# Filler matmuls on the tensor engine ahead of the first input projections and ahead of the last down projection

A Trainium2 kernel in raw Bass, reviewed for correctness before it was run.

## The reference

~~~python
import jax, jax.numpy as jnp
from jax import lax
import numpy as np
D_MODEL = 1024
BATCH = 1
SEQ = 1024
DEPTH = 1
DEC_BATCH = 8
DEC_SEQ = 16
PAST_LEN = 256
CHUNK = 64
HGRN_BLOCK = CHUNK // 4
A_HEADS = 4
A_DK = 128
A_DV = 128
A_WIDTH = A_HEADS * A_DV
B_WIDTH = D_MODEL // 2
CONV_W = 3
D_FF = 2816
N_IN = 4 * A_WIDTH + 3 * B_WIDTH
EPS = 1e-6
kernel_name = 'hybrid_hgrn2_shortconv_convffn_stream_step'
def rmsnorm(x, g):
    xf = x.astype(jnp.float32)
    y = xf * lax.rsqrt(jnp.mean(xf * xf, axis=-1, keepdims=True) + EPS)
    return (y * g.astype(jnp.float32)).astype(x.dtype)
def causal_dwconv(u, buf, w):
    L = u.shape[1]
    full = jnp.concatenate([buf.astype(u.dtype), u], axis=1)
    y = full[:, 0:L] * w[0]
    for k in range(1, CONV_W):
        y = y + full[:, k:k + L] * w[k]
    return y, full[:, -(CONV_W - 1):]
def hgrn_lower_bounds(lb_logits):
    p = jax.nn.softmax(lb_logits.astype(jnp.float32), axis=0)
    g = jnp.cumsum(p, axis=0)
    return g - g[0:1]
def hgrn_block(S, q, k, v, logf):
    L = q.shape[1]
    b = jnp.cumsum(logf, axis=1)
    o_inter = jnp.einsum('blhk,bhkv->blhv', q * jnp.exp(b), S)
    causal = (jnp.arange(L)[:, None] >= jnp.arange(L)[None, :])[None, :, :, None, None]
    decay = jnp.exp(jnp.where(causal, b[:, :, None] - b[:, None, :], -jnp.inf))
    A = jnp.einsum('btshk,bthk->btsh', decay * k[:, None], q)
    o_intra = jnp.einsum('btsh,bshv->bthv', A, v)
    b_last = b[:, -1]
    kd = k * jnp.exp(b_last[:, None] - b)
    S_new = jnp.exp(b_last)[..., None] * S + jnp.einsum('blhk,blhv->bhkv', kd, v)
    return S_new, o_inter + o_intra
def hgrn_scan(S0, q, k, v, logf):
    B, T = q.shape[:2]
    nb = T // HGRN_BLOCK
    def to_blocks(a):
        return a.reshape(B, nb, HGRN_BLOCK, *a.shape[2:]).swapaxes(0, 1)
    def step(S, blk):
        return hgrn_block(S, *blk)
    S, o = lax.scan(step, S0, (to_blocks(q), to_blocks(k), to_blocks(v), to_blocks(logf)))
    return S, o.swapaxes(0, 1).reshape(B, T, *o.shape[3:])
def token_mixer(h, S0, conv_buf, lb, w_in, a_norm, w_pa, conv_w, w_pb, w_bgate, w_o):
    B, L, _ = h.shape
    a, bw = A_WIDTH, B_WIDTH
    q, f, i, g, bg, cg, xv = jnp.split(h @ w_in, [a, 2 * a, 3 * a, 4 * a, 4 * a + bw, 4 * a + 2 * bw], axis=-1)
    shp = (B, L, A_HEADS, A_DK)
    qa = jax.nn.silu(q.astype(jnp.float32)).reshape(shp)
    z = f.astype(jnp.float32).reshape(shp)
    lbh = lb.reshape(A_HEADS, A_DK)
    logf = jnp.logaddexp(jnp.log(lbh), jnp.log1p(-lbh) + jax.nn.log_sigmoid(z))
    ka = (1.0 - lbh) * jax.nn.sigmoid(-z)
    va = i.astype(jnp.float32).reshape(B, L, A_HEADS, A_DV)
    S0 = S0.astype(jnp.float32)
    if L > CHUNK:
        S, o = hgrn_scan(S0, qa, ka, va, logf)
    else:
        S, o = hgrn_block(S0, qa, ka, va, logf)
    o = rmsnorm(o, a_norm) * jax.nn.silu(g.astype(jnp.float32).reshape(B, L, A_HEADS, A_DV))
    y_a = o.reshape(B, L, A_WIDTH).astype(h.dtype) @ w_pa
    u, new_buf = causal_dwconv(cg * xv, conv_buf, conv_w)
    y_b = (bg * u) @ w_pb
    ga, gb = jnp.split(jax.nn.sigmoid(h @ w_bgate), 2, axis=-1)
    return (ga * y_a + gb * y_b) @ w_o, S, new_buf
def conv_ffn(h, buf, w_up, conv_w, w_down):
    gate, val = jnp.split(h @ w_up, 2, axis=-1)
    gate, new_buf = causal_dwconv(gate, buf, conv_w)
    return (jax.nn.silu(gate) * val) @ w_down, new_buf
def trunk(x, c, S_in, cb_in, fb_in, lbs, params):
    (w_ada, b_ada, g_pre_mix, g_post_mix, g_pre_ffn, g_post_ffn, w_in, a_norm, w_pa,
     conv_w, w_pb, w_bgate, w_o, w_up, ffn_conv_w, w_down) = params
    cs = jax.nn.silu(c)
    new_S, new_cb, new_fb = [], [], []
    for l in range(DEPTH):
        ada = cs @ w_ada[l] + b_ada[l]
        sh1, sc1, gt1, sh2, sc2, gt2 = jnp.split(ada[:, None, :], 6, axis=-1)
        h = rmsnorm(x, g_pre_mix[l]) * (1.0 + sc1) + sh1
        m, S, cb = token_mixer(h, S_in[l], cb_in[l], lbs[l], w_in[l], a_norm[l], w_pa[l],
                               conv_w[l], w_pb[l], w_bgate[l], w_o[l])
        x = x + gt1 * rmsnorm(m, g_post_mix[l])
        h = rmsnorm(x, g_pre_ffn[l]) * (1.0 + sc2) + sh2
        ff, fb = conv_ffn(h, fb_in[l], w_up[l], ffn_conv_w[l], w_down[l])
        x = x + gt2 * rmsnorm(ff, g_post_ffn[l])
        new_S.append(S)
        new_cb.append(cb)
        new_fb.append(fb)
    return x, jnp.stack(new_S).astype(x.dtype), jnp.stack(new_cb), jnp.stack(new_fb)
def setup_inputs(seed: int = 0) -> dict:
    key = jax.random.key(seed)
    ks = jax.random.split(key, 32)
    D = D_MODEL
    def nrm(k, shape, scale):
        return jax.random.normal(k, shape, jnp.float32) * scale
    return {
        'x_prompt': nrm(ks[0], (BATCH, SEQ, D), 1.0),
        'x_sample': nrm(ks[1], (DEC_BATCH, DEC_SEQ, D), 1.0),
        'state_hgrn': nrm(ks[2], (DEPTH, DEC_BATCH, A_HEADS, A_DK, A_DV), 0.5),
        'state_conv': nrm(ks[3], (DEPTH, DEC_BATCH, CONV_W - 1, B_WIDTH), 1.0),
        'state_ffn_conv': nrm(ks[4], (DEPTH, DEC_BATCH, CONV_W - 1, D_FF), 1.0),
        'c_prompt': nrm(ks[5], (BATCH, D), 1.0),
        'c_sample': nrm(ks[6], (DEC_BATCH, D), 1.0),
        'w_ada': nrm(ks[7], (DEPTH, D, 6 * D), 0.5 * D ** -0.5),
        'b_ada': nrm(ks[8], (DEPTH, 6 * D), 0.02),
        'g_pre_mix': 1.0 + nrm(ks[9], (DEPTH, D), 0.05),
        'g_post_mix': 1.0 + nrm(ks[10], (DEPTH, D), 0.05),
        'g_pre_ffn': 1.0 + nrm(ks[11], (DEPTH, D), 0.05),
        'g_post_ffn': 1.0 + nrm(ks[12], (DEPTH, D), 0.05),
        'w_in': nrm(ks[13], (DEPTH, D, N_IN), D ** -0.5),
        'hgrn_lb_logits': nrm(ks[14], (DEPTH, A_WIDTH), 1.0),
        'hgrn_norm': 1.0 + nrm(ks[15], (DEPTH, A_DV), 0.05),
        'w_pa': nrm(ks[16], (DEPTH, A_WIDTH, D), A_WIDTH ** -0.5),
        'conv_w': nrm(ks[17], (DEPTH, CONV_W, B_WIDTH), CONV_W ** -0.5),
        'w_pb': nrm(ks[18], (DEPTH, B_WIDTH, D), B_WIDTH ** -0.5),
        'w_bgate': nrm(ks[19], (DEPTH, D, 2 * D), D ** -0.5),
        'w_o': nrm(ks[20], (DEPTH, D, D), D ** -0.5),
        'w_up': nrm(ks[21], (DEPTH, D, 2 * D_FF), D ** -0.5),
        'ffn_conv_w': nrm(ks[22], (DEPTH, CONV_W, D_FF), CONV_W ** -0.5),
        'w_down': nrm(ks[23], (DEPTH, D_FF, D), D_FF ** -0.5),
    }
def reference(x_prompt, x_sample, state_hgrn, state_conv, state_ffn_conv, c_prompt, c_sample,
              w_ada, b_ada, g_pre_mix, g_post_mix, g_pre_ffn, g_post_ffn, w_in, hgrn_lb_logits,
              hgrn_norm, w_pa, conv_w, w_pb, w_bgate, w_o, w_up, ffn_conv_w, w_down):
    params = (w_ada, b_ada, g_pre_mix, g_post_mix, g_pre_ffn, g_post_ffn, w_in, hgrn_norm, w_pa,
              conv_w, w_pb, w_bgate, w_o, w_up, ffn_conv_w, w_down)
    lbs = hgrn_lower_bounds(hgrn_lb_logits)
    B = x_prompt.shape[0]
    dt = x_prompt.dtype
    S0 = jnp.zeros((DEPTH, B, A_HEADS, A_DK, A_DV), jnp.float32)
    cb0 = jnp.zeros((DEPTH, B, CONV_W - 1, B_WIDTH), dt)
    fb0 = jnp.zeros((DEPTH, B, CONV_W - 1, D_FF), dt)
    y_prompt, s_hgrn_p, s_conv_p, s_ffn_p = trunk(x_prompt, c_prompt, S0, cb0, fb0, lbs, params)
    y_sample, s_hgrn_s, s_conv_s, s_ffn_s = trunk(x_sample, c_sample, state_hgrn, state_conv,
                                                  state_ffn_conv, lbs, params)
    return (y_prompt, y_sample, s_hgrn_p, s_conv_p, s_ffn_p, s_hgrn_s, s_conv_s, s_ffn_s)
_drawn_inputs = setup_inputs
def setup_inputs(seed=0):
    import zlib
    import numpy as np
    out = dict(_drawn_inputs(seed))
    spreads = {}
    factors = {'state_hgrn': 8.0, 'g_post_mix': 3.64, 'g_post_ffn': 4.1, 'hgrn_norm': 5.395}
    for name, (base, spread) in spreads.items():
        noise = np.random.default_rng([zlib.crc32(name.encode()), seed]).standard_normal(out[name].shape)
        drawn = base * np.exp(spread * noise) if base else spread * noise
        out[name] = __import__('jax').numpy.asarray(drawn.astype(out[name].dtype))
    for name, factor in factors.items():
        out[name] = (out[name] * factor).astype(out[name].dtype)
    return out
~~~

## The kernel before

This version passed the check below.

Parts that the change does not touch are left out, as marked.

~~~python
from contextlib import ExitStack
import concourse.bass as bass
from concourse import mybir
P = 128
F32 = mybir.dt.float32
F32R = mybir.dt.float32r
U32 = mybir.dt.uint32
ALU = mybir.AluOpType
ACT = mybir.ActivationFunctionType
NEG_HUGE = -3.0e38
LN_FLOOR = 2.0 ** -63
EPS = 1e-6
class Link:
    def __init__(self, eng, sem, base=0):
        self.eng, self.sem, self.base, self.n = eng, sem, base, 0
    def __call__(self, ins):
        self.n += 1
        ins.then_inc(self.sem, 1)
        self.eng.wait_ge(self.sem, self.base + self.n)
def build_trunk(nc, io):
    NP_, D = io["x_prompt"].shape[1:]
    NB, LS = io["x_sample"].shape[:2]
    DFF = io["w_down"].shape[1]
    AW = io["w_pa"].shape[1]
    BW = io["w_pb"].shape[1]
    H = AW // P
    T = NP_ + NB * LS
    KD = D // P
    KF = DFF // P
    KB = BW // P
    NT = T // P
    NPT = NP_ // P
    NG, G = 3, T // 3
    C = NB + 1
    HALF = D // 2
    assert NB * LS == P and G <= 512 and io["state_hgrn"].shape[0] == 1 and KF % 2 == 0
    assert NG * G == T and 2 * G <= NP_ < 3 * G and H == KB == 4 and H * P == 512
    REST = NP_ - 2 * G
    w_in, w_bgate, w_up = io["w_in"][0], io["w_bgate"][0], io["w_up"][0]
    gate_scratch = nc.dram_tensor("gate_rows_scratch", (2, C, D), F32, kind="Internal").ap()
    kfv_scratch = nc.dram_tensor("k_logf_v_scratch", (3, P, H, T), F32, kind="Internal").ap()
    x1_scratch = nc.dram_tensor("x_after_mixer_scratch", (T, D), F32, kind="Internal").ap()
    top = ExitStack()
    sems, kept, parts = {}, {}, [1]
    def sem(name):
        if name.startswith(("ws_", "late_")):
            if name not in kept:
                kept[name] = nc.alloc_semaphore(name)
            return kept[name]
        if name not in sems:
            sems[name] = nc.alloc_semaphore(f"{name}_part{parts[0]}")
# ... lines 52 to 60 left out
    def sb(ctx, name, shape, dt=F32, side="left"):
        return ctx.enter_context(nc.sbuf_tensor(name, shape, dt, side=side))
    def pb(ctx, name, shape):
        return ctx.enter_context(nc.psum_tensor(name, shape, F32))
    def f32(ap):
        return ap.bitcast(F32)
    PASSES = ((0, 0), (0, 1), (1, 0))
    SLOTS = 2
    def give_slots(eng, names):
        for name in names:
            eng.sem_inc(sem(name), SLOTS)
    def pairs(eng, count, body):
        with eng.Fori(0, count // 2, 1) as i:
            for s in range(2):
                body(i, s)
# ... lines 76 to 78 left out
    class WeightStream:
# ... lines 80 to 86 left out
            if raw is None:
                raw = self.raw[:, s, 0:k * P].rearrange("p (k m) -> p k m", m=P)
            hold(sp, self.name + "_lo", u * 2 + (s + 1))
            sp.dma_start(raw, src.rearrange("(k p) m -> p k m", p=P)).then_inc(sem(f"{self.name}_in{s}"), 16)
        def split(self, pool, u, s, k, raw=None):
            if raw is None:
                raw = self.raw[:, s, :k * P].rearrange("p (k m) -> p k m", m=P)
            hi, lo = (self.halves[:, s, n, :k * P].rearrange("p (k m) -> p k m", m=P) for n in range(2))
            pool.wait_ge(sem(f"{self.name}_in{s}"), u * 16 + 16)
            pool.wait_ge(sem(self.name + "_mm"), u * (2 * NG) + (s + 1) * NG)
            pool.tensor_tensor(hi, raw, ones[:, 0:1].unsqueeze(1).to_broadcast([P, k, P]), ALU.mult) \
                .then_inc(sem(self.name + "_hi"), 1)
            pool.wait_ge(sem(self.name + "_hi"), u * 2 + (s + 1))
            pool.tensor_tensor(lo, raw, f32(hi), ALU.subtract).then_inc(sem(self.name + "_lo"), 1)
        def high(self, act, u, s, k):
            raw, hi = self.raw[:, s, :k * P], self.halves[:, s, 0, :k * P]
            act.wait_ge(sem(f"{self.name}_in{s}"), u * 16 + 16)
            act.wait_ge(sem(self.name + "_mm"), u * (2 * NG) + (s + 1) * NG)
            act.activation(hi, raw, ACT.Copy).then_inc(sem(self.name + "_hi"), 1)
        def low(self, pool, u, s, k):
            pool.wait_ge(sem(self.name + "_hi"), u * 2 + (s + 1))
            pool.tensor_tensor(self.halves[:, s, 1, :k * P], self.raw[:, s, :k * P], f32(self.halves[:, s, 0, :k * P]),
                               ALU.subtract).then_inc(sem(self.name + "_lo"), 1)
        def product(self, pe, u, s, k, moving, bank, between=None):
            pe.wait_ge(sem(self.name + "_lo"), u * 2 + (s + 3))
            for g in range(NG):
                out, free, value = bank(g)
                pe.wait_ge(sem(free), value)
                for j, (a, b) in enumerate(PASSES):
                    for kt in range(k):
                        last = pe.matmul(out[:, 0:G], self.halves[:, s, a, kt * P:(kt + 1) * P],
                                         moving[:, b, kt, g * G:(g + 1) * G],
                                         start=(j == 0 and kt == 0), stop=(j == 2 and kt == k - 1))
                    if j == 2:
                        last.then_inc(sem(self.name + "_mm"), 1)
                    if between is not None:
                        between(g * 3 + j)
        def arrived(self, eng, u, s, g=NG - 1):
            eng.wait_ge(sem(self.name + "_mm"), u * (2 * NG) + (s * NG + SLOTS * NG + g + 1))
    def groups(ps):
        return ps[:, :, 0:G]
    def by_group(ap):
        return ap.rearrange("p (g t) -> p g t", t=G)
    with top:
        ident = sb(top, "ident", [P, P])
        ones = sb(top, "ones", [P, P])
        eps = sb(top, "eps", [P, 1])
        cols = sb(top, "param_cols", [P, 6 * P])
        scale1 = sb(top, "scale1", [P, KD, C])
        shift1 = sb(top, "shift1", [P, KD, C])
        scale2 = sb(top, "scale2", [P, KD, C])
        shift2 = sb(top, "shift2", [P, KD, C])
        log_bounds = sb(top, "log_lower_bounds", [P, 2, H])
        log_lb, log_1mlb = log_bounds[:, 0, :], log_bounds[:, 1, :]
        new_conv = sb(top, "new_conv", [P, 2 * NB * KB + 2 * KB])
        new_ffn = sb(top, "new_ffn", [P, 2 * NB * KF + 2 * KF])
        before_h = ExitStack()
        wada_first = sb(before_h, "w_ada_first", [P, KD, 2 * D])
        before_h.close()
        h = sb(top, "h", [P, 2, KD, T], F32R)
        Q = sb(top, "q", [P, H, T], side="right")
        M = sb(top, "middle", [P, KD, T])
        def two_slots(ps, name, u, s):
            return lambda g: (ps[s][:, g, :], f"{name}_pfree{s}", u + 1)
        def modulate(dve, name, u, s, pT, full, scale, shift, sample=False):
            t = u * 2 + s
            buf = full[:, s % full.shape[1], :].rearrange("p (k t) -> p k t", t=P)
            src = pT.rearrange("p a (k t) -> p (a k) t", t=P)
            if sample:
                view = lambda ap: ap.rearrange("p k (b l) -> p k b l", l=LS)
                sc, sh = (m[:, :, 1:C].unsqueeze(3).to_broadcast([P, KD, NB, LS]) for m in (scale, shift))
            else:
                view = lambda ap: ap
                sc, sh = (m[:, :, 0:1].to_broadcast([P, KD, P]) for m in (scale, shift))
            dve.wait_ge(sem(name + "_xT"), t + 3)
            dve.wait_ge(sem(name + "_lo"), t + (2 if full.shape[1] == 1 else 1))
            dve.tensor_tensor(view(buf), view(src), sc, ALU.mult).then_inc(sem(name + "_pT"), 1)
            dve.wait_ge(sem(name + "_pT"), t + 3)
            dve.tensor_tensor(view(buf), view(buf), sh, ALU.add).then_inc(sem(name + "_h"), 1)
# ... lines 166 to 187 left out
        def transposes(pe, name, u, s, xn, pT):
# ... lines 189 to 191 left out
            for k in range(KD):
                last = pe.transpose(pT[:, s, k // 4, (k % 4) * P:(k % 4 + 1) * P], xn[:, s % xn.shape[1], k * P:(k + 1) * P],
                                    ident[:, :])
            last.then_inc(sem(name + "_xT"), 1)
        o_bada, o_fcw, o_gmix = 0, 6 * KD, 6 * KD + 3 * KF
# ... lines 197 to 208 left out
        def state_ffn_cols(f):
            return cols[:, o_fst:o_fst + n_fst].rearrange("p (bw f) -> p f bw", f=KF)[:, f]
        mixer = ExitStack()
        ws = WeightStream("ws", sb(mixer, "ws_raw", [P, 2, KD * P]), sb(mixer, "ws_halves", [P, 2, 2, KD * P], F32R))
        bada = cols[:, o_bada:o_bada + 6 * KD].rearrange("p (s k) -> p s k", k=KD)
        def by_channel(ap):
            return ap.rearrange("p (c k) -> p k c", k=KD)
        N_QFI = 3 * H
        ROUND = 2 * D
        SLICES = 4
        ada = sb(mixer, "ada_rest", [P, 4, C * KD])
        ctx = ExitStack()
        with ctx:
# ... lines 222 to 229 left out
            stat = sb(ctx, "stat", [P, NT, 4])
            pada = pb(ctx, "p_ada", [P, 512])
            pcolumns = pb(ctx, "p_ada_columns", [P, 512])
            first_psum = ExitStack()
            pT = pb(first_psum, "p_xT", [P, 2, 2, 512])
            pcol = pb(first_psum, "p_cols", [P, 2, 512])
            first_psum.close()
            ps = [pb(ctx, f"p_proj{s}", [P, NG, 512]) for s in range(2)]
            xp_dram = io["x_prompt"][0]
            xs_dram = io["x_sample"].rearrange("b l d -> (b l) d")
            N_ROWS_IN = 13
            ft = [M[:, n, :] for n in range(4)]
            kst, lst, vst = (M[:, 4 + n, :] for n in range(3))
            AFTER = (2, 2, 2, 1, 1, 0)
# ... lines 244 to 306 left out
            def qfi_gpsimd(pool):
                pool.memset(ident[:, :], 0.0).then_inc(sem("ident_zero"), 1)
                pool.memset(cs[:, :, :], 0.0).then_inc(sem("cs_zero"), 1)
                pool.memset(ones[:, :], 1.0).then_inc(sem("consts"), 1)
                pool.memset(eps[:, :], EPS).then_inc(sem("consts"), 1)
                pool.wait_ge(sem("ident_zero"), 1)
                pool.affine_select(out=ident[:, :], in_=ident[:, :], compare_op=ALU.not_equal, fill=1.0,
                                   base=0, pattern=[[-1, P]], channel_multiplier=1).then_inc(sem("ident"), 1)
                pool.wait_ge(sem("consts"), 2)
                for s in range(2):
# ... lines 317 to 323 left out
            def qfi_scalar(act):
# ... lines 325 to 352 left out
                for i in range(2):
                    for n in range(2):
                        u, s, hd = i * 3, n, i * 2 + n
                        ws.arrived(act, u, s)
                        act.activation(by_group(Q[:, hd, :]), groups(ps[s]), ACT.Silu).then_inc(sem(f"qfi_pfree{s}"), 1)
                    act.preload_act_table_set("natural_log_exp_and_others")
                    for n in range(2):
                        u, s, hd = i * 3 + 1, n, i * 2 + n
                        ws.arrived(act, u, s)
                        if hd:
                            act.wait_ge(sem("f_kexp"), hd)
                            act.wait_ge(sem("f_done"), hd)
                        link(act.activation(by_group(ft[1][:, :]), groups(ps[s]), ACT.Abs))
                        link(act.activation(ft[1][:, :], ft[1][:, :], ACT.Exp, scale=-1.0))
                        act.activation(ft[1][:, :], ft[1][:, :], ACT.Ln, bias=1.0).then_inc(sem("f_softplus"), 1)
# ... lines 368 to 380 left out
                    for n in range(2):
                        u, s, hd = i * 3 + 2, n, i * 2 + n
                        ws.arrived(act, u, s)
                        if hd:
                            act.wait_ge(sem("v_out"), 16 * hd)
                        act.activation(by_group(vst[:, :]), groups(ps[s]), ACT.Copy).then_inc(sem(f"qfi_pfree{s}"), 1)
                        act.wait_ge(sem(f"qfi_pfree{s}"), 3 * i + 4)
                        act.dma_start(kfv_scratch[2, :, hd, :], vst[:, :]).then_inc(sem("v_out"), 16)
                for name in ("k_out", "f_out", "v_out"):
                    act.wait_ge(sem(name), 16 * H)
            def qfi_vector(dve):
# ... lines 392 to 395 left out
                def keep_rows(i):
                    dve.wait_ge(sem("ada_done"), SLICES + i * KD)
                    dve.tensor_copy(arow[:, :], pada[:, :]).then_inc(sem("ada_rows"), 1)
                def normalise(t):
                    dve.wait_ge(sem("in_rstd"), t + 1)
# ... lines 401 to 407 left out
                for n, r in enumerate(stack_rows):
                    dve.tensor_copy(cols[:, n * P:n * P + r], pcol[:, n // 4, (n % 4) * P:(n % 4) * P + r]) \
                        .then_inc(sem("cols"), 1)
                dve.wait_ge(sem("cols"), 6)
                lg = cols[:, o_lb:o_lb + H]
                link = Link(dve, sem("lb_step"))
                dve.tensor_tensor(tiny[:, 0], lg, lg, ALU.subtract).then_inc(sem("lb_shifted"), 1)
# ... lines 415 to 425 left out
                dve.wait_ge(sem("ada_first"), 1)
                dve.tensor_copy(arow[:, :], pada[:, :]).then_inc(sem("ada_rows"), 1)
                dve.wait_ge(sem("ada_T"), 1)
                for n, dst in ((1, scale1), (0, shift1)):
# ... lines 430 to 432 left out
                dve.scalar_tensor_tensor(scale1[:, :, :], scale1[:, :, :], 1.0,
                                         cols[:, o_gmix:o_gmix + KD].unsqueeze(2).to_broadcast([P, KD, C]),
                                         ALU.add, ALU.mult).then_inc(sem("ada_gain"), 1)
                dve.wait_ge(sem("ada_gain"), 1)
# ... lines 437 to 451 left out
                for hd in range(H):
                    i, s = hd // 2, hd % 2
                    z, step = groups(ps[s]), [by_group(f[:, :]) for f in ft]
                    lb = log_lb[:, hd:hd + 1]
                    ws.arrived(dve, i * 3 + 1, s)
# ... lines 457 to 477 left out
            def qfi_tensor(pe):
                def ada_slice(k, w):
                    for j in range(4):
                        last = pe.matmul(pada[32 * j:32 * j + 32, :], cs[:, k, :], w[:, j * HALF:(j + 1) * HALF],
                                         start=(k == 0), stop=(k == KD - 1))
                    return last
                def ada_transposes(n):
                    pe.wait_ge(sem("ada_rows"), n)
                    if n > 1:
                        pe.wait_ge(sem("ada_sum"), 2 * (n - 1))
                    for i in range(4):
                        last = pe.transpose(pcolumns[:, i * P:(i + 1) * P], arow[:, i * P:(i + 1) * P], ident[:, :])
                    last.then_inc(sem("ada_T"), 1)
                pe.wait_ge(sem("ident"), 1)
                pe.wait_ge(sem("c_in"), 32)
                pe.transpose(pcol[:, 1, 2 * P:2 * P + C * KD], rows[0:C * KD, 6, :], ident[0:C * KD, 0:C * KD]) \
                    .then_inc(sem("c_T"), 1)
                pe.wait_ge(sem("cs"), 1)
                def to_channels(t):
                    pe.wait_ge(sem("in_xn"), t + 1)
                    pe.wait_ge(sem("in_pT"), t + 1)
                    for k in range(KD):
                        last = pe.transpose(pT[:, t % 2, k // 4, (k % 4) * P:(k % 4 + 1) * P], xt[t][:, k * P:(k + 1) * P],
                                            ident[:, :])
                    last.then_inc(sem("in_xT"), 1)
                for k in range(KD):
                    if 2 * k < NPT:
                        to_channels(2 * k)
                        to_channels(2 * k + 1)
                    elif 2 * k == NPT:
                        to_channels(NPT)
                    if k == 5:
                        pe.wait_ge(sem("rows_in"), 16 * N_ROWS_IN)
                        for n, r in enumerate(stack_rows):
                            last = pe.transpose(pcol[:, n // 4, (n % 4) * P:(n % 4) * P + r], rows[0:r, n, :],
                                                ident[0:r, 0:r])
                        last.then_inc(sem("rows_T"), 1)
                    pe.wait_ge(sem(f"wada_in{k}"), 16)
                    last = ada_slice(k, wada_first[:, k])
                    if k == KD - 1:
                        last.then_inc(sem("ada_first"), 1)
                ada_transposes(1)
                def first_products():
                    def part(s, g, j):
                        a, b = PASSES[j]
                        for kt in range(KD):
                            last = pe.matmul(ps[s][:, g, 0:G], ws.halves[:, s, a, kt * P:(kt + 1) * P],
                                             h[:, b, kt, piece(g)], start=(j == 0 and kt == 0),
                                             stop=(j == 1 and kt == KD - 1))
                        return last
                    for g in range(NG):
                        pe.wait_ge(sem("h_hi"), (g + 1) * KD)
                        if g == NG - 1:
                            pe.wait_ge(sem("h_sample_hi"), 1)
                        for s in range(2):
                            pe.wait_ge(sem("ws_lo"), s + 3)
                            part(s, g, 0)
                            part(s, g, 2)
                    for s in range(2):
                        for g in range(NG):
                            pe.wait_ge(sem("h_lo_pool"), (g + 1) * KD // 2)
                            pe.wait_ge(sem("h_lo_dve"), (g + 1) * KD // 2)
                            part(s, g, 1).then_inc(sem("ws_mm"), 1)
                def turn(i, first):
                    m = 0
                    for n in range(6):
                        if not (first and n < 2):
                            ws.product(pe, i * 3 + n // 2, n % 2, KD, h, two_slots(ps, "qfi", i * 3 + n // 2, n % 2))
                        elif n == 0:
                            first_products()
                        for _ in range(AFTER[n]):
                            pe.wait_ge(sem(f"wada_slice{m % SLICES}"), i * (KD // SLICES * 16) + (m // SLICES + 1) * 16)
                            if m == 0:
                                pe.wait_ge(sem("ada_rows"), i + 1)
                            ada_slice(m, wada[:, m % SLICES]).then_inc(sem("ada_done"), 1)
                            m += 1
                    if first:
                        ada_transposes(2)
                turn(0, True)
                turn(1, False)
        rec = ExitStack()
        HW = H * P
        RL = sb(rec, "decays", [P, 2, 2, HW])
        KQ = sb(rec, "k_q_chunk", [P, 2, 2, HW])
        Vc = sb(rec, "v_chunk", [P, 2, HW])
        E = sb(rec, "exp_decays", [P, 2, 2, HW // 2])
# ... lines 564 to 570 left out
        A = sb(rec, "attention", [P, HW])
        S = sb(rec, "state", [P, HW])
        LEVELS = P.bit_length() - 1
        SLEVELS = LS.bit_length() - 1
# ... lines 575 to 580 left out
        pl_odd, pt = work[:, 1, :], work[:, 2, :]
        a_norm = cols[:, o_an:o_an + 1]
        CHUNK_STARTS = ("on", "state", "kdt", "fin", "taken", "lnms")
        def heads(ap):
# ... lines 585 to 622 left out
        def chunk_dve(dve, x, u, s, tok, levels, state_update, at_level):
            c = u * 2 + s
            L2, T1 = 2 * levels, levels + 1
            R_, K_, Q_ = R[:, s, :], Kc[:, s, :], Q[:, :, tok]
# ... lines 627 to 630 left out
            def take_diagonal():
                dve.wait_ge(sem(x + "diag"), c + 1)
                dve.wait_ge(sem(x + "taken"), c * T1 + 1)
                dve.sem_inc(sem("dve_passed"), 1)
                dve.copy_predicated(heads(A[:, :]), ident[:, :].bitcast(U32).unsqueeze(1).to_broadcast([P, H, P]),
                                    heads(px[:, :])).then_inc(sem(x + "taken"), 1)
            def take(l):
# ... lines 638 to 679 left out
        def chunk_step(pe, x, u, s, tok, levels, step, inter, state_product):
            c = u * 2 + s
            T1 = levels + 1
            if step == "in":
                chunk_in(pe, x, u, s)
                pe.wait_ge(sem(x + "kdt"), c + 1)
                for hd in range(H):
                    last = pe.transpose(head(pt, hd), head(Vc[:, s, :], hd), ident[:, :])
                last.then_inc(sem(x + "vT"), 1)
                pe.wait_ge(sem(x + "lnms"), c + 1)
                for hd in range(H):
                    last = pe.matmul(head(px, hd), head(Kc[:, s, :], hd), Q[:, hd, tok], start=True, stop=True)
                last.then_inc(sem(x + "diag"), 1)
            elif step == "kd":
                pe.wait_ge(sem(x + "fin"), c * 2 + 2)
                pe.wait_ge(sem(x + "vt"), c + 1)
                for hd in range(H):
                    last = pe.transpose(head(pt, hd), head(Kd, hd), ident[:, :])
                last.then_inc(sem(x + "kdT"), 1)
            elif step == "o":
# ... lines 700 to 703 left out
                for hd in range(H):
                    pe.matmul(head(po, hd), head(vt, hd), head(A, hd), start=True, stop=x == "s_")
                    last = inter(hd)
                last.then_inc(sem(x + "o"), 1)
# ... lines 708 to 710 left out
            elif step == "ms":
                pe.wait_ge(sem(x + "sq"), c + 1)
                pe.wait_ge(sem(x + "state"), c * H + (H + 1))
                pe.matmul(px[:, :], ones[:, :], Qb[:, :], start=True, stop=True).then_inc(sem(x + "ms"), 1)
            else:
                l = step
# ... lines 717 to 719 left out
                for hd in range(H):
                    last = pe.matmul(pl[:, l % 2, hd * P // 2:(hd + 1) * P // 2], head(Kl[:, l % 2, :], hd),
                                     Ql[:, l % 2, hd * P // 2:(hd + 1) * P // 2], start=True, stop=True)
                last.then_inc(sem(x + "lev"), 1)
        nothing = lambda l: None
        TM, SG = M[:, 0:KB, :], M[:, KB:KB + H, :]
        U0 = N_QFI // 2
        FIRST_COL = (4 * AW + BW, 4 * AW + 2 * BW, 4 * AW)
# ... lines 728 to 789 left out
        def g_vector(dve):
# ... lines 791 to 812 left out
            for n in range(2):
                link(dve.tensor_tensor(rest[:, 3 * n], rest[:, 3 * n], cols[:, o_gpost + n * KD:o_gpost + (n + 1) * KD]
                                       .unsqueeze(1).to_broadcast([P, C, KD]), ALU.mult))
            dve.sem_inc(sem("gates_ready"), 1)
            link(dve.tensor_copy(shift2[:, :, :], by_channel(ada[:, 1])))
            link(dve.scalar_tensor_tensor(scale2[:, :, :], by_channel(ada[:, 2]), 1.0,
                                          cols[:, o_gffn:o_gffn + KD].unsqueeze(2).to_broadcast([P, KD, C]),
                                          ALU.add, ALU.mult))
            dve.wait_ge(sem("gates_T"), 1)
# ... lines 822 to 825 left out
        def g_tensor(pe):
            def inter(hd):
                if hd == 0:
                    pe.wait_ge(sem("s_S0"), 16 * NB)
                for b in range(NB):
                    at = slice(hd * P + b * LS, hd * P + (b + 1) * LS)
                    last = pe.matmul(po[:, at], head(S0[b], hd), Qb[:, at], start=False,
                                     stop=(b == NB - 1), skip_group_check=True)
                return last
            def state_product(b):
# ... lines 836 to 838 left out
                for hd in range(H):
                    last = pe.matmul(head(pst[b % 2], hd), head(kdm, hd), head(vt, hd), start=True, stop=True)
                last.then_inc(sem("s_mm"), 1)
            def last_ada_columns():
                pe.wait_ge(sem("ada_rows"), 3)
                pe.wait_ge(sem("ada_sum"), 4)
                for i in range(4):
                    last = pe.transpose(pcolumns[:, i * P:(i + 1) * P], arow[:, i * P:(i + 1) * P], ident[:, :])
                last.then_inc(sem("ada_T"), 1)
            def gate_rows():
                pe.wait_ge(sem("gates_ready"), 1)
                pe.wait_ge(sem("qfi_pfree1"), N_QFI // 2 + 1)
                for n in range(2):
                    last = pe.transpose(pgate[0:C * KD, n * P:(n + 1) * P], ada[:, 3 * n, :], ident[:, :])
                last.then_inc(sem("gates_T"), 1)
            steps = {3: last_ada_columns, 6: gate_rows, 8: "in", 9: 0, 11: 1, 12: 2, 14: 3, 16: "kd", 18: "o", 34: "ms"}
# ... lines 855 to 865 left out
        U = sb(rec, "conv_in", [P, 2 + NP_])
        Us = sb(rec, "conv_in_samples", [P, NB, 2 + LS])
        y = sb(rec, "conv_out", [P, T])
        taps = sb(rec, "conv_taps", [P, 3])
        cw = cols[:, o_cw:o_cw + 3 * KB].rearrange("p (w j) -> p w j", j=KB)
        cst = cols[:, o_cst:o_cst + n_cst].rearrange("p (b w j) -> p b w j", w=2, j=KB)
        n_s = 2 * NB * KB
        ncs = new_conv[:, 0:n_s].rearrange("p (b w j) -> p b w j", w=2, j=KB)
        ncp = new_conv[:, n_s:].rearrange("p (w j) -> p w j", j=KB)
        U1 = U0 + H // 2
        TURNS, CHUNKS, TILES = KB, NPT, 3 * KB
        L7, L8 = LEVELS, LEVELS + 1
        DIAGONAL_AT = 5
# ... lines 879 to 1028 left out
        def ring_vector(dve):
# ... lines 1030 to 1043 left out
            def take_diagonal(c):
# ... lines 1045 to 1048 left out
                dve.sem_inc(sem("dve_passed"), 1)
                dve.copy_predicated(heads(A[:, :]), ident[:, :].bitcast(U32).unsqueeze(1).to_broadcast([P, H, P]),
                                    heads(po[:, :])).then_inc(sem("p_taken"), 1)
            def take(c, l):
# ... lines 1053 to 1173 left out
        def ring_tensor(pe):
            RUNS = ((5, 6, 6, 7, 7, 9, 10, 11, 12, 13, 14, 15, 15),
# ... lines 1176 to 1214 left out
            def kd_tokens(c):
                pe.wait_ge(sem("p_fin"), c + 1)
                pe.wait_ge(sem("p_vt"), c + 1)
                for hd in range(H):
                    last = pe.transpose(head(pt, hd), head(Kd, hd), ident[:, :])
                last.then_inc(sem("p_kdT"), 1)
            def readout(c):
# ... lines 1222 to 1227 left out
                for hd in range(H):
                    pe.matmul(head(po, hd), head(vt, hd), head(A, hd), start=True, stop=False)
                    last = pe.matmul(head(po, hd), head(S, hd), head(Qb, hd), start=False, stop=True)
                last.then_inc(sem("p_o"), 1)
            def state_product(c):
# ... lines 1233 to 1237 left out
                for hd in range(H):
                    last = pe.matmul(head(px, hd), head(kdt, hd), head(vt, hd), start=True, stop=True)
                last.then_inc(sem("p_st"), 1)
            def mean_squares(c):
# ... lines 1242 to 1244 left out
                pe.wait_ge(sem("p_state"), (c + 1) * H)
                pe.matmul(px[:, :], ones[:, :], Qb[:, :], start=True, stop=True).then_inc(sem("p_ms"), 1)
            def steps_at(done):
                for c in range(CHUNKS):
# ... lines 1249 to 1261 left out
        U_MIX = (N_QFI + 4 * KB) // 2
        HALVES = ((D, io["w_pb"][0], U_MIX), (0, io["w_pa"][0], U_MIX + KD))
# ... lines 1264 to 1403 left out
        U = sb(late, "gate_in", [P, 2 + NP_], side="right")
# ... lines 1405 to 1410 left out
        with ctx:
            wup = WeightStream("wup", wup_raw, sb(ctx, "wup_halves", [P, 2, 2, KD * P], F32R))
            X = sb(ctx, "x_tile_mid", [P, 2, D])
            ps = [pb(ctx, f"p_up{s}", [P, NG, 512]) for s in range(2)]
            pdn = pb(ctx, "p_down", [P, 2, 512])
            raw = [Q[:, 0, 0:D], Q[:, 1, 0:D], Q[:, 2, 0:D], Q[:, 3, 0:D], X[:, 0, :], X[:, 1, :], Q[:, 0, 0:D], Q[:, 1, 0:D]]
# ... lines 1417 to 1435 left out
            TURNS, DOWNS = KF // 2, NT * 2
            fcw = cols[:, o_fcw:o_fcw + 3 * KF].rearrange("p (w f) -> p w f", f=KF)
            fst = cols[:, o_fst:o_fst + n_fst].rearrange("p (b w f) -> p b w f", w=2, f=KF)
            nfs = new_ffn[:, 0:n_fst].rearrange("p (b w f) -> p b w f", w=2, f=KF)
            nfp = new_ffn[:, n_fst:].rearrange("p (w f) -> p w f", f=KF)
# ... lines 1441 to 1443 left out
            HISTORY = [(new_ffn[:, 0:P], ffn_s[0:P, :]), (new_ffn[:, P:2 * P], ffn_s[P:2 * P, :]),
# ... lines 1445 to 1448 left out
            def history_psum(n):
                return ps[0][0:HISTORY[n][0].shape[1], n // 4, (n % 4) * P:(n % 4 + 1) * P]
            with nc.Block() as block:
                @block.sync
                def _(sp):
# ... lines 1454 to 1488 left out
                    sp.wait_ge(sem("x1"), NPT)
                    load_gate(sp, mix_gate, 0, True, "gate_mix_s_in")
                    store(NPT // 2, 0, x1_scratch[NPT * P:, :])
                    sp.wait_ge(sem("m_mm"), NT + 1)
# ... lines 1493 to 1509 left out
                    load_gate(sp, gate[0], 1, False, "gate_in")
                    load_gate(sp, gate[1], 1, True, "gate_in")
                    load_x1(0)
                    load_x1(1)
# ... lines 1514 to 1577 left out
                def _(act):
# ... lines 1579 to 1615 left out
                    act.preload_act_table_set("silu_and_others")
                    def hidden(g, f, following=True):
                        n = g * 2 + f
                        gate = ps[0]
                        wup.arrived(act, n, 0)
                        act.wait_ge(sem("conv_read"), n + 1)
# ... lines 1622 to 1652 left out
                def _(dve):
# ... lines 1654 to 1671 left out
                    with dve.Fori(0, NPT // 2 - 1, 1) as i:
                        for s in range(2):
                            modulate(dve, "mid", i, s, t_slot(s), full, scale2, shift2)
                            residual(i + 1, s, False)
                    residual(NPT // 2, 0, True)
                    def low_half(t):
                        tok = slice(t * P, (t + 1) * P)
# ... lines 1679 to 1702 left out
                    STEPS = 7
                    def hidden(g, f):
# ... lines 1705 to 1719 left out
                        dve.wait_ge(sem("gate_silu"), n + 1)
                        dve.tensor_tensor(by_group(y[:, :]), by_group(y[:, :]), groups(ps[1]), ALU.mult) \
                            .then_inc(sem("ff_full"), 1)
                        dve.wait_ge(sem("ff_full"), n + 1)
# ... lines 1724 to 1769 left out
                def _(pe):
# ... lines 1771 to 1781 left out
                    def to_channels(u, s):
# ... lines 1783 to 1785 left out
                        for k in range(KD):
                            last = pe.transpose(t_slot(s)[:, k // 4, (k % 4) * P:(k % 4 + 1) * P], xn[s][:, k * P:(k + 1) * P],
                                                ident[:, :])
                        last.then_inc(sem("mid_xT"), 1)
                    for j, (a, b) in enumerate(((0, 0), (1, 0), (0, 1))):
# ... lines 1791 to 1810 left out
                    def first_up(s, g):
                        pe.wait_ge(sem("wup_lo"), s + 3)
                        pe.wait_ge(sem("mid_lo"), SLOTS + 3 * (g + 1))
                        for j, (a, b) in enumerate(PASSES):
                            for kt in range(KD):
                                last = pe.matmul(ps[s][:, g, 0:G], wup.halves[:, s, a, kt * P:(kt + 1) * P],
                                                 h[:, b, kt, g * G:(g + 1) * G],
                                                 start=(j == 0 and kt == 0), stop=(j == 2 and kt == KD - 1))
                        return last
                    pe.wait_ge(sem("x1"), NPT)
                    first_up(0, 0)
                    first_up(0, 1)
                    to_channels(NPT // 2, 0)
                    pe.wait_ge(sem("x1"), NT)
                    first_up(1, 0)
                    pe.wait_ge(sem("mid_pT"), NPT + SLOTS)
                    first_up(1, 1)
                    first_up(0, 2).then_inc(sem("wup_mm"), NG)
                    first_up(1, 2).then_inc(sem("wup_mm"), NG)
                    def up(g, f):
                        for s in range(2):
                            wup.product(pe, g * 2 + f, s, KD, h, two_slots(ps, "wup", g * 2 + f, s))
                    def down(g):
                        pe.wait_ge(sem("ff_lo"), g * 2 + 3)
                        pe.wait_ge(sem("wd_lo"), g + 2)
                        for n in range(DOWNS):
                            t, half = n // 2, n % 2
                            pe.wait_ge(sem("down_free"), g * DOWNS + (n + 1))
                            for j, (a, b) in enumerate(PASSES):
                                for f in range(2):
                                    last = pe.matmul(pdn[:, half, :], ff[:, a, f, t * P:(t + 1) * P],
                                                     wd[:, b, f, half * HALF:(half + 1) * HALF],
                                                     start=(j == 0 and f == 0), stop=(j == 2 and f == 1))
                            last.then_inc(sem("down_mm"), 1)
                    up(0, 1)
                    with pe.Fori(1, TURNS, 1) as g:
                        up(g, 0)
                        down(g - 1)
                        up(g, 1)
                    pe.wait_ge(sem("conv_read"), KF + 1)
                    pe.wait_ge(sem("wup_pfree0"), KF + 1)
                    for n, (src, _) in enumerate(HISTORY):
                        last = pe.transpose(history_psum(n), src, ident[:, :])
                    last.then_inc(sem("history_T"), 1)
                    down(TURNS - 1)
        late.close()
_ORDER = ["x_prompt", "x_sample", "state_hgrn", "state_conv", "state_ffn_conv", "c_prompt", "c_sample", "w_ada",
          "b_ada", "g_pre_mix", "g_post_mix", "g_pre_ffn", "g_post_ffn", "w_in", "hgrn_lb_logits", "hgrn_norm",
          "w_pa", "conv_w", "w_pb", "w_bgate", "w_o", "w_up", "ffn_conv_w", "w_down"]
def output_shapes(shape):
    depth, batch, heads, dk, dv = shape["state_hgrn"]
    return {
        "y_prompt": shape["x_prompt"],
        "y_sample": shape["x_sample"],
        "hgrn_prompt": (depth, shape["x_prompt"][0], heads, dk, dv),
        "conv_prompt": (depth, shape["x_prompt"][0], *shape["state_conv"][2:]),
        "ffn_prompt": (depth, shape["x_prompt"][0], *shape["state_ffn_conv"][2:]),
        "hgrn_sample": shape["state_hgrn"],
        "conv_sample": shape["state_conv"],
        "ffn_sample": shape["state_ffn_conv"],
    }
def kernel(**inputs):
    import numpy as np
    import concourse.bacc as bacc
    from concourse.bass_utils import run_bass_kernel_spmd
    nc = bacc.Bacc("TRN2", target_bir_lowering=False, num_devices=1, dynamic_dma_scratch_size=1024)
    arrays = {name: np.ascontiguousarray(inputs[name]) for name in _ORDER}
    io = {name: nc.dram_tensor(name, a.shape, F32, kind="ExternalInput").ap() for name, a in arrays.items()}
    outs = output_shapes({name: tuple(a.shape) for name, a in arrays.items()})
    for name, shape in outs.items():
        io[name] = nc.dram_tensor(name, tuple(shape), F32, kind="ExternalOutput").ap()
    build_trunk(nc, io)
    result = run_bass_kernel_spmd(nc, [arrays], core_ids=[0])
    return tuple(result.results[0][name] for name in outs)
~~~

## The change

The change keeps the tensor engine active through two waits, so that its clock does not fall back to half rate before the next dense burst. A helper `keep_busy` multiplies the identity by the resident parameter columns into a PSUM bank whose contents are not used afterwards. It runs seven times after the first ada transposes and three times after the history transposes, just before the last `down`. The results are discarded and no semaphore is added.

~~~diff
--- before.py
+++ after.py
@@ -122,8 +122,11 @@
                     if between is not None:
                         between(g * 3 + j)
         def arrived(self, eng, u, s, g=NG - 1):
             eng.wait_ge(sem(self.name + "_mm"), u * (2 * NG) + (s * NG + SLOTS * NG + g + 1))
+    def keep_busy(pe, bank, count):
+        for _ in range(count):
+            pe.matmul(bank[:, :], ident[:, :], cols[:, 0:4 * P], start=True, stop=True)
     def groups(ps):
         return ps[:, :, 0:G]
     def by_group(ap):
         return ap.rearrange("p (g t) -> p g t", t=G)
@@ -516,8 +519,9 @@
                     last = ada_slice(k, wada_first[:, k])
                     if k == KD - 1:
                         last.then_inc(sem("ada_first"), 1)
                 ada_transposes(1)
+                keep_busy(pe, pada, 7)
                 def first_products():
                     def part(s, g, j):
                         a, b = PASSES[j]
                         for kt in range(KD):
@@ -1851,8 +1855,9 @@
                     pe.wait_ge(sem("wup_pfree0"), KF + 1)
                     for n, (src, _) in enumerate(HISTORY):
                         last = pe.transpose(history_psum(n), src, ident[:, :])
                     last.then_inc(sem("history_T"), 1)
+                    keep_busy(pe, ps[1][:, 2, :], 3)
                     down(TURNS - 1)
         late.close()
 _ORDER = ["x_prompt", "x_sample", "state_hgrn", "state_conv", "state_ffn_conv", "c_prompt", "c_sample", "w_ada",
           "b_ada", "g_pre_mix", "g_post_mix", "g_pre_ffn", "g_post_ffn", "w_in", "hgrn_lb_logits", "hgrn_norm",
~~~

## The check

The check is the build for the chip, then a run in the instruction-level simulator with its race detector on. The run must end, and the outputs must be finite and agree with the reference within bounds. The ways it can end:

A. it passes
B. a data race: two accesses to the same memory (SBUF, PSUM or DRAM) that nothing orders, a PSUM bank conflict among them
C. a semaphore race: a wait that different increments can meet, or an increment or clear that is not ordered with a wait and can change what the wait sees
D. deadlock or hang: instructions wait on each other for ever, whether the build finds the cycle, the simulator stops, or the run times out
E. NaN or inf turns up in an output or on the way
F. wrong values: finite, but they differ from the reference by more than the check allows
G. a read of memory that was never written or still holds another tile's data, or an access out of bounds
H. the build refuses the kernel: no space, an operand or instruction that the hardware rules do not allow, or a check of the builder such as low-precision accumulation
I. the chip stops the program with an error

## The review, before the run

**Site 2, `keep_busy(pe, ps[1][:, 2, :], 3)`. This place deserves the least trust.**

`ps[1]` holds the value half of the FFN. Its visible reader is the vector engine: `dve.tensor_tensor(by_group(y[:, :]), by_group(y[:, :]), groups(ps[1]), ALU.mult)`. That read follows `dve.wait_ge(sem("gate_silu"), n + 1)`, and `groups` covers group 2, columns 0:G with G = 1152/3 = 384. The filler writes columns 0:512 of that same bank.

The counts run as follows, with KF = 22 and TURNS = 11:
- The last loop trip, g = 10, ends in `up(10, 1)`, which is u = 21.
- Its product for s = 1 waits for `wup_pfree1` >= 22, which covers the release of unit 20 only.
- PE then waits for `conv_read` >= 23 and `wup_pfree0` >= 23. Both concern the gate path: `ps[0]` and the convolution input.
- Release of unit 21 in `ps[1]` would be `wup_pfree1` >= 23, or an equivalent wait on `ff_full`. Neither appears before the filler.
- The first wait that covers the vector engine's multiply is `ff_lo`, inside `down(TURNS - 1)`, after the filler.

Could `conv_read` imply that the multiply is done? Its increment is in omitted lines. By its name and its use in ACT's `hidden`, it marks that the convolution has read its input. SiLU and then the multiply come after that. PE therefore has only the history transposes between those waits and its write, while the last unit still needs a full SiLU pass.

So a PE write and a DVE read of one bank are unordered, over all four quadrants. The Trainium skill's "PSUM — Partial Sum Buffer" page says such an overlap is a collision, not something the chip arbitrates. If the write lands first, the last FFN block is multiplied by parameter columns. `ps[0][:, 2, :]` would have been free: `history_psum` uses index `n // 4`, and `wup_pfree0` has been waited on.

**Operand `cols[:, 0:4 * P]`, both sites.**

The columns are filled by `dve.tensor_copy(cols[:, n * P:n * P + r], ...)` for six stacks, with r rows each. The visible parameters total 48+66+8+16+8+4+1+12+64+352 = 579 columns out of 768, so gaps exist. Stack 0 visibly holds 48+66+8 = 122 rows; the norm and bound columns could raise that to 127. Some columns below 512 are therefore very probably never written and hold NaN in the simulator.

At site 1 the NaN lands in `pada` and is overwritten later. A check on intermediate values would still stop there, earlier than site 2. Omitted lines could contain a memset, but none is shown.

**Site 1, `keep_busy(pe, pada, 7)`: ordering is safe.**
- DVE's `tensor_copy(arow[:, :], pada[:, :])` increments `ada_rows`, and `ada_transposes(1)` waits for it. The old contents have been read.
- DVE passes `wait_ge(sem("cols"), 6)` before that increment, so the `cols` writes are ordered before PE's read.
- The next use is `ada_slice(0, ...)` with `start=(k == 0)`. It restarts all four 32-partition strips and all 512 columns on the same in-order engine.
- `keep_rows` reads only after `ada_done`.

**Checked and closed.**
- `ident` is [128, 128] fp32 and the moving operand is [128, 512] fp32. The output is exactly one bank.
- Slicing `bank[:, :]` works on a tensor and on an AP alike.
- `ident` and `cols` live in `top`, so they are still allocated at site 2.
- No wait or increment is added, so no semaphore count changes and no new deadlock appears.
- `pdn` and the history banks in `ps[0]` are untouched.

The missing release of `ps[1]` is the strongest finding. The unwritten parameter columns are second, and would come first if the simulator stops at a NaN on the way.

Chances: A 5%, B 57%, C 1%, D 1%, E 15%, F 5%, G 14%, H 1%, I 1%.

Forecast: B

## The result

The version read memory that it had not written, or went out of bounds.

~~~text
RuntimeError: Attempt to read data for sbuf tensor param_cols (id: 9) accessed memory that's partially uninitialized
~~~

## The repair

A later version passed the same check. Against the failing version:

~~~diff
--- before.py
+++ after.py
@@ -119,19 +119,19 @@
                                          start=(j == 0 and kt == 0), stop=(j == 2 and kt == k - 1))
                     if j == 2:
                         last.then_inc(sem(self.name + "_mm"), 1)
                     if between is not None:
                         between(g * 3 + j)
         def arrived(self, eng, u, s, g=NG - 1):
             eng.wait_ge(sem(self.name + "_mm"), u * (2 * NG) + (s * NG + SLOTS * NG + g + 1))
     def keep_busy(pe, bank, count):
         for _ in range(count):
-            pe.matmul(bank[:, :], ident[:, :], cols[:, 0:4 * P], start=True, stop=True)
+            pe.matmul(bank[:, 0:n_fst], ident[:, :], cols[:, o_fst:o_fst + n_fst], start=True, stop=True)
     def groups(ps):
         return ps[:, :, 0:G]
     def by_group(ap):
         return ap.rearrange("p (g t) -> p g t", t=G)
     with top:
         ident = sb(top, "ident", [P, P])
         ones = sb(top, "ones", [P, P])
         eps = sb(top, "eps", [P, 1])
         cols = sb(top, "param_cols", [P, 6 * P])
@@ -514,19 +514,19 @@
                         for n, r in enumerate(stack_rows):
                             last = pe.transpose(pcol[:, n // 4, (n % 4) * P:(n % 4) * P + r], rows[0:r, n, :],
                                                 ident[0:r, 0:r])
                         last.then_inc(sem("rows_T"), 1)
                     pe.wait_ge(sem(f"wada_in{k}"), 16)
                     last = ada_slice(k, wada_first[:, k])
                     if k == KD - 1:
                         last.then_inc(sem("ada_first"), 1)
                 ada_transposes(1)
-                keep_busy(pe, pada, 7)
+                keep_busy(pe, pada, 9)
                 def first_products():
                     def part(s, g, j):
                         a, b = PASSES[j]
                         for kt in range(KD):
                             last = pe.matmul(ps[s][:, g, 0:G], ws.halves[:, s, a, kt * P:(kt + 1) * P],
                                              h[:, b, kt, piece(g)], start=(j == 0 and kt == 0),
                                              stop=(j == 1 and kt == KD - 1))
                         return last
                     for g in range(NG):
@@ -1850,19 +1850,19 @@
                     with pe.Fori(1, TURNS, 1) as g:
                         up(g, 0)
                         down(g - 1)
                         up(g, 1)
                     pe.wait_ge(sem("conv_read"), KF + 1)
                     pe.wait_ge(sem("wup_pfree0"), KF + 1)
                     for n, (src, _) in enumerate(HISTORY):
                         last = pe.transpose(history_psum(n), src, ident[:, :])
                     last.then_inc(sem("history_T"), 1)
-                    keep_busy(pe, ps[1][:, 2, :], 3)
+                    keep_busy(pe, ps[0][:, 2, :], 4)
                     down(TURNS - 1)
         late.close()
 _ORDER = ["x_prompt", "x_sample", "state_hgrn", "state_conv", "state_ffn_conv", "c_prompt", "c_sample", "w_ada",
           "b_ada", "g_pre_mix", "g_post_mix", "g_pre_ffn", "g_post_ffn", "w_in", "hgrn_lb_logits", "hgrn_norm",
           "w_pa", "conv_w", "w_pb", "w_bgate", "w_o", "w_up", "ffn_conv_w", "w_down"]
 def output_shapes(shape):
     depth, batch, heads, dk, dv = shape["state_hgrn"]
     return {
         "y_prompt": shape["x_prompt"],
~~~

## Which parts matter

Each of these was run through the same check:

- only the part of the repair at lines 128 to 128 (from `pe.matmul(bank[:, :], ident[:, :], cols[:, 0:4 * P], start=True, stop=`) of the failing version: failed with a data race ("PsumBankConflict: PSUM bank conflict (core 0): DVE READ(p_up1) and the earlier PE WRITE(p_up1) both use PSUM bank 5, partitions 0-31, and nothing orders them: the earlier instruction is PE instruction #9222 and engine DVE is only synchronized with PE instructions through #9213. Two engines may not access one 2048-byte PSUM bank within the same 32-partition quadrant at the same time, reads included and whether or not their bytes overlap (here partitions 0-127 on PE and 0-127 on DVE): the bank is one single-ported RAM per partition and the hardware does no")
- only the part of the repair at lines 523 to 523 (from `keep_busy(pe, pada, 7)`) of the failing version: read memory that it had not written, or went out of bounds, as before
- only the part of the repair at lines 1859 to 1859 (from `keep_busy(pe, ps[1][:, 2, :], 3)`) of the failing version: read memory that it had not written, or went out of bounds, as before
- the repair without its part at lines 128 to 128 (from `pe.matmul(bank[:, :], ident[:, :], cols[:, 0:4 * P], start=True, stop=`) of the failing version: read memory that it had not written, or went out of bounds, as before
- the repair without its part at lines 523 to 523 (from `keep_busy(pe, pada, 7)`) of the failing version: passed the check
- the repair without its part at lines 1859 to 1859 (from `keep_busy(pe, ps[1][:, 2, :], 3)`) of the failing version: failed with a data race ("PsumBankConflict: PSUM bank conflict (core 0): DVE READ(p_up1) and the earlier PE WRITE(p_up1) both use PSUM bank 5, partitions 0-31, and nothing orders them: the earlier instruction is PE instruction #9224 and engine DVE is only synchronized with PE instructions through #9215. Two engines may not access one 2048-byte PSUM bank within the same 32-partition quadrant at the same time, reads included and whether or not their bytes overlap (here partitions 0-127 on PE and 0-127 on DVE): the bank is one single-ported RAM per partition and the hardware does no")

## Why

**The fault.** The helper's moving operand covers columns that no instruction had written:

`pe.matmul(bank[:, :], ident[:, :], cols[:, 0:4 * P], start=True, stop=True)`

`cols` is the tensor named `param_cols`, 6 * 128 = 768 columns wide. It is not filled end to end. The six copies write `cols[:, n * P:n * P + r]`, where `r` comes from `stack_rows`. Stack n therefore leaves columns n * 128 + r to n * 128 + 127 unwritten whenever r is below 128. The filler reads columns 0 to 511, which are stacks 0 to 3 with any gaps between them. The tool reports that as "partially uninitialized".

This is not a copy arriving late. The vector engine passes `dve.wait_ge(sem("cols"), 6)` before it increments `ada_rows`, and `ada_transposes(1)` makes the tensor engine wait for `ada_rows`. All six copies were done before the first filler. The unwritten space was a layout gap.

The printed offsets point at stack 0. `o_gmix` is 48 + 66 = 114, and its 8 columns end at 122. What follows, and the values in `stack_rows`, are in omitted lines, so the exact gap columns cannot be named.

**Which filler stops first.** The message does not name the instruction. Both calls read the same columns on the same in-order engine, and written bytes do not become unwritten. A column missing at the second site was missing at the first. The first of the seven matmuls into `pada` is therefore the likely stop.

**The second fault behind it.** The filler after the history transposes writes `ps[1][:, 2, :]`. PE has waited there for `conv_read` and `wup_pfree0`, but for no release of the last unit in `ps[1]`. With the operand line alone repaired, the run fails on exactly this: a DVE read and an earlier PE write of `p_up1`, bank 5, with nothing ordering them. The likely reader is the multiply that takes `groups(ps[1])`, though the message names no line.

**The repair, by the runs.**
- Line 128 removes the reported fault. It reads `cols[:, o_fst:o_fst + n_fst]`, one parameter of 2 * 8 * 22 = 352 columns that is entirely written, and writes only that many output columns. Without this line the original message returns. It is a cure: the unwritten bytes are no longer read.
- Line 1859 removes the race by moving the filler to `ps[0]`, for which PE has waited on `wup_pfree0`. Without this line the bank conflict remains. It does nothing for the reported message: applied alone, that message stays.
- Line 523, 7 to 9 fillers, has nothing to do with either fault. The repair passes without it.

Lines 128 and 1859 together are enough for the check. Line 1859 also changes the count from 3 to 4. The change of bank and the change of count were not run separately. The bank is what the conflict message concerns.

**Not settled.** The evidence does not give which columns below 512 were unwritten, nor whether the second site's operand would have been refused independently of the first.

## On a chip

The unwritten read alone would probably do no harm at the `pada` site: by the code, `ada_slice(0, ...)` restarts the whole bank with `start=(k == 0)` before anything reads it. The hidden race on `ps[1]` would matter if the two accesses overlapped in time, since the Trainium skill's "PSUM — Partial Sum Buffer" page states that such a collision raises an error and can corrupt the colliding read. It would also matter with no overlap if the filler wrote before the read, since the vector engine would then take the filler's values.

## The review in hindsight

The review named the cause and chose another letter. It wrote that "Some columns below 512 are therefore very probably never written" and that a stop there would come "earlier than site 2". It still gave G 14% and forecast B.

Two steps went wrong. It took the unwritten columns as NaN travelling into `pada`, "A check on intermediate values", which moved weight to E. The simulator refuses the read itself, so landing in a discarded bank does not help. Then "The missing release of `ps[1]` is the strongest finding" ranked the faults by certainty, while the question was which one the run meets first. The review's own order put site 1 ahead.

The column argument rested on two counts. "579 columns out of 768, so gaps exist" is true but does not by itself place a gap below column 512, because the first four stacks could be full with 67 columns left over. The offset sum 48 + 66 + 8 = 122 for stack 0 was the stronger evidence, and the review had it.

The race analysis was right. The run with only the operand line repaired failed on bank 5 of `p_up1`, as the count of `wup_pfree1` predicted.

## What to carry to other kernels

A filler instruction whose result is discarded still reads its operands and writes its bank, so check both as for real work. When an operand slice spans a packed buffer, compare it with the widths the writers fill, not with the allocated shape. For the bank, find the wait that covers its last reader before the filler. When a change holds two faults, forecast the one the run meets first.
